# A change to a kernel

A Trainium2 kernel in raw Bass. Each change is traced through the code before it is run; then its result is given, and at the end why.

## The inputs

From the reference program:

~~~python
D_MODEL = 1024
BATCH = 1
SEQ = 512
DEPTH = 1
N_META = 16
D_CONV_GRP = D_MODEL
CONV_WIDTH = 3
CONV_HEADS = 8
SSD_HEADS = 16
SSD_HEAD_DIM = 64
D_SSD = SSD_HEADS * SSD_HEAD_DIM
SSD_GROUPS = 4
D_STATE = 128
SSD_CONV = 4
CHUNK = 128
D_MIX = D_CONV_GRP + D_SSD
SSD_XBC = D_SSD + 2 * SSD_GROUPS * D_STATE
D_IN_PROJ = 3 * D_CONV_GRP + D_SSD + SSD_XBC + SSD_HEADS
N_EXPERTS = 32
TOP_K = 4
D_FF = D_MODEL
SWIGLU_ALPHA = 1.702
SWIGLU_LIMIT = 7.0
MOE_BLOCK = 128
EPS = 1e-5
kernel_name = "hymba_conv_ssd_moe_layer"
_drawn_inputs = setup_inputs
def setup_inputs(seed: int = 0) -> dict:
    key = jax.random.key(seed)
    ks = jax.random.split(key, 24)
    f32 = jnp.float32
    nrm = lambda k, shp, s: jax.random.normal(k, shp, f32) * s
    dt = jnp.exp(jax.random.uniform(ks[9], (DEPTH, SSD_HEADS), f32)
                 * (jnp.log(0.1) - jnp.log(0.001)) + jnp.log(0.001))
    return {
        "x": nrm(ks[0], (BATCH, SEQ, D_MODEL), 1.0),
        "meta_tokens": nrm(ks[1], (N_META, D_MODEL), 1.0),
        "norm_mix_w": 1.0 + nrm(ks[2], (DEPTH, D_MODEL), 0.02),
        "w_in": nrm(ks[3], (DEPTH, D_MODEL, D_IN_PROJ), D_MODEL ** -0.5),
        "conv_short_w": nrm(ks[4], (DEPTH, CONV_WIDTH, D_CONV_GRP), CONV_WIDTH ** -0.5),
        "conv_norm_w": 1.0 + nrm(ks[5], (DEPTH, D_CONV_GRP), 0.02),
        "ssd_conv_w": nrm(ks[6], (DEPTH, SSD_CONV, SSD_XBC), SSD_CONV ** -0.5),
        "ssd_conv_b": nrm(ks[7], (DEPTH, SSD_XBC), 0.01),
        "ssd_dt_bias": dt + jnp.log(-jnp.expm1(-dt)),
        "ssd_a_log": jnp.log(jax.random.uniform(ks[8], (DEPTH, SSD_HEADS), f32, 1.0, 16.0)),
        "ssd_d": 1.0 + nrm(ks[10], (DEPTH, SSD_HEADS), 0.1),
        "ssd_norm_w": 1.0 + nrm(ks[11], (DEPTH, D_SSD), 0.02),
        "w_out": nrm(ks[12], (DEPTH, D_MIX, D_MODEL), D_MIX ** -0.5),
        "norm_ffn_w": 1.0 + nrm(ks[13], (DEPTH, D_MODEL), 0.02),
        "router_w": nrm(ks[14], (DEPTH, D_MODEL, N_EXPERTS), D_MODEL ** -0.5),
        "router_b": nrm(ks[15], (DEPTH, N_EXPERTS), 0.01),
        "w_gate_up": nrm(ks[16], (DEPTH, N_EXPERTS, D_MODEL, 2 * D_FF), D_MODEL ** -0.5),
        "b_gate_up": nrm(ks[17], (DEPTH, N_EXPERTS, 2 * D_FF), 0.01),
        "w_down": nrm(ks[18], (DEPTH, N_EXPERTS, D_FF, D_MODEL), D_FF ** -0.5),
        "b_down": nrm(ks[19], (DEPTH, N_EXPERTS, D_MODEL), 0.01),
        "norm_final_w": 1.0 + nrm(ks[20], (D_MODEL,), 0.02),
    }
def setup_inputs(seed=0):
    import zlib
    import numpy as np
    out = dict(_drawn_inputs(seed))
    spreads = {}
    factors = {'b_gate_up': 8.0, 'b_down': 8.0, 'norm_final_w': 2.946}
    for name, (base, spread) in spreads.items():
        noise = np.random.default_rng([zlib.crc32(name.encode()), seed]).standard_normal(out[name].shape)
        drawn = base * np.exp(spread * noise) if base else spread * noise
        out[name] = __import__('jax').numpy.asarray(drawn.astype(out[name].dtype))
    for name, factor in factors.items():
        out[name] = (out[name] * factor).astype(out[name].dtype)
    return out
~~~

## The kernel

This version passes the check below. Parts that the changes do not touch are left out, as marked.

~~~python
from contextlib import ExitStack
import numpy as np
import concourse.bass as bass
from concourse import mybir
F32 = mybir.dt.float32
F32R = mybir.dt.float32r
BF16 = mybir.dt.bfloat16
I32 = mybir.dt.int32
U32 = mybir.dt.uint32
ALU = mybir.AluOpType
ACT = mybir.ActivationFunctionType
AX_X = mybir.AxisListType.X
ds = bass.ds
P = 128
D = 1024
KC = D // P
META = 16
SEQ = 512
LEN = META + SEQ
TT = SEQ // P
HEADS, HD = 16, 64
GROUPS = 4
PER_GROUP = HEADS // GROUPS
XBC_TILES = 16
EXPERTS, TOPK = 32, 4
EPS = 1e-5
ALPHA, LIMIT = 1.702, 7.0
BLOCK = 96
BLOCKS_MAX = -(-SEQ // BLOCK)
CAPACITY = BLOCKS_MAX * BLOCK
# ... lines 31 to 39 stand in the diff
PAR = {}
_n = 0
# ... lines 42 to 46 left out
class Steps:
    def __init__(self, eng, sem):
        self.eng, self.sem, self.before, self.n = eng, sem, 0, 0
    def done(self, ins):
        ins.then_inc(self.sem, 1)
        self.n += 1
    def settled(self):
        self.eng.wait_ge(self.sem, self.before + self.n)
    def enter(self, i, per):
        self.start, self.per = self.before + self.n, per
        self.before, self.n = i * per + self.start, 0
# ... lines 58 to 64 stand in the diff
            return ctx.enter_context(nc.semaphore(name))
        def sb(name, shape, dt=F32):
            return ctx.enter_context(nc.sbuf_tensor(name, shape, dt))
        acs_d = nc.dram_tensor("acs_scratch", [TT, HEADS, P], F32).ap()
# ... lines 69 to 78 stand in the diff
        w_hi = sb("w_hi", [P, 2, KC * P], F32R)
        w_lo = sb("w_lo", [P, 2, KC * P], F32R)
# ... lines 81 to 88 stand in the diff
            n = int(np.prod(shape))
            v = region[:, at:at + n]
            if len(shape) == 2:
                v = v.rearrange("p (a b) -> p a b", a=shape[0])
            if len(shape) == 3:
                v = v.rearrange("p (a b c) -> p a b c", a=shape[0], b=shape[1])
            return v
# ... lines 96 to 118 left out
        h2 = view(reg_a, 0, TT, D)
        w_ffn, w_fin = view(reg_k, 0, D), view(reg_k, D, D)
# ... lines 121 to 127 stand in the diff
        logit = view(reg_a, 4864, EXPERTS)
        flag = view(reg_a, 4928, EXPERTS, BLOCKS_MAX - 1)
        cum = view(reg_a, 5120, EXPERTS * (BLOCKS_MAX - 1))
        hit = view(reg_a, 5312, EXPERTS * (BLOCKS_MAX - 1))
        hit2 = view(reg_a, 5504, EXPERTS * (BLOCKS_MAX - 1))
# ... lines 133 to 148 stand in the diff
        wdt = sb("wdt", [P, KC * HEADS])
        dtk = sb("dtk", [P, (TT + 1) * 80])
        dec = sb("dec", [P, HEADS])
        ident = sb("ident", [P, P])
# ... lines 153 to 171 left out
        pos_f = sb("pos_f", [P, TT * TOPK])
        pos_i = sb("pos_i", [P, TT * TOPK], U32)
# ... lines 174 to 182 stand in the diff
        w_in = [sem(f"w_in{s}") for s in range(SLOTS)]
        consts = sem("consts")
# ... lines 185 to 189 left out
        tile_done, free_a, free_b = sem("tile_done"), sem("free_a"), sem("free_b")
# ... lines 191 to 201 left out
        yz_ready, group_done, ys_ready = sem("yz_ready"), sem("group_done"), sem("ys_ready")
# ... lines 203 to 205 left out
        wout_used = sem("wout_used")
        n2T_done, n2T_ready, logit_done, top_ready, gate_e, m_ready = (
# ... lines 208 to 218 stand in the diff
            [sem(f"yk_in{n}") for n in range(3)], sem("o_sum"), sem("o_ms"), sem("o_ready"), sem("out_out"))
        yk_half = [sem("yk_half_first"), sem("yk_half_last")]
# ... lines 221 to 224 left out
        B_TILES, B_USES = 6, 8
        TD_B = XBC_TILES
        TD_C = TD_B + B_USES * TT
# ... lines 228 to 233 left out
        LAST_TILE = [2, 3, 4, 5, 6, 7, 0, 1]
# ... lines 235 to 247 stand in the diff
            return par[:, ds(PAR[name] + at, n)]
        block = ctx.enter_context(nc.Block())
        @block.sync
        def _(sp):
            for n in range(4):
                sp.dma_start(nT[:, 2 * n:2 * n + 2, :], xT_d[:, 2 * n:2 * n + 2, :]).then_inc(xT_in[n], 16)
                if n == 0:
                    sp.dma_start(par[:, :], par_d).then_inc(par_in, 16)
            sp.dma_start(slot(0)[:, 0:KC * 256], win_d[0]).then_inc(w_in[0], 16)
            sp.dma_start(wdt[:, :], wdt_d).then_inc(par_in, 16)
            sp.dma_start(slot(1)[:, 0:KC * 256], win_d[1]).then_inc(w_in[1], 16)
            sp.dma_start(rw[:, :], rw_d).then_inc(router_in, 16)
            sp.dma_start(rb[:, :], rb_d).then_inc(router_in, 16)
            def hold(sem, value):
                sp.wait_ge(sem, value)
                sp.sem_inc(sp_passed, 1)
# ... lines 264 to 287 left out
            for s in range(4):
                if s < 3:
                    sp.wait_ge(wl_ready, WT_B + B_TILES * (TT - 1) + 4 + s)
                sp.dma_start(slot(s)[:, 0:KC * 256], win_d[8 + 3 * TT + s]).then_inc(w_in[s], 16)
            sp.wait_ge(y_done, TT)
            def wout(r, s):
                sp.dma_start(slot(s)[:, 0:2 * D], wout_d[r]).then_inc(w_in[s], 16)
# ... lines 295 to 300 left out
            sp.dma_start(reg_k[:, :], rows_d).then_inc(rows_in, 16)
# ... lines 302 to 307 stand in the diff
            for m in range(TT):
                sp.wait_ge(n2_ready, m + 1)
                sp.dma_start(n2_d[m * P:(m + 1) * P, :], n2b[:, m % 2, :]).then_inc(n2_out[m % 2], 16)
                if m + 2 < TT:
                    sp.dma_start(x_res[:, m % 2, :], xrow_d[(m + 2) * P:(m + 3) * P, :]).then_inc(x_res_in[m % 2], 16)
                if m == 2:
                    for n in range(8):
# ... lines 315 to 317 left out
                        else:
                            q = n % SLOTS
                            sp.dma_start(slot(q), moe_d[0, q]).then_inc(w_in[q], 16)
# ... lines 321 to 323 left out
            sp.dma_start(blocks[0:1, 2 * EXPERTS:2 * LIST],
# ... lines 325 to 353 stand in the diff
                    for hf in range(2):
                        sp.dma_start(yk[:, 2 * hf:2 * hf + 2, :], rows[:, 2 * hf:2 * hf + 2, :]
                                     ).then_inc(yk_in[0] if hf == 0 else yk_half[m // (TT - 1)], 16)
            for m in range(TT):
                sp.wait_ge(o_ready, m + 1)
                sp.dma_start(out_d[m * P:(m + 1) * P, :], o_sb[m]).then_inc(out_out, 16)
            sp.wait_ge(out_out, 16 * TT)
        @block.gpsimd
        def _(pool):
# ... lines 363 to 367 left out
            steps.done(g.memset(ones_bf[:, :], 1.0))
# ... lines 369 to 374 stand in the diff
            g.affine_select(out=mask[:, :], in_=mask[:, :], compare_op=ALU.is_ge, fill=0.0, base=0,
                            pattern=[[1, P]], channel_multiplier=-1).then_inc(consts, 1)
            g.affine_select(out=lt_bf[:, :], in_=ones_bf[:, :], compare_op=ALU.is_gt, fill=0.0, base=0,
                            pattern=[[1, P]], channel_multiplier=-1).then_inc(consts, 1)
# ... lines 379 to 386 left out
            g.iota(v3[:, :, :, 0], pattern=[[P, TT], [0, TOPK]], base=0, channel_multiplier=1).then_inc(consts, 1)
            g.iota(v3[:, :, :, 1], pattern=[[P, TT], [SEQ, TOPK]], base=0, channel_multiplier=1).then_inc(consts, 1)
            b2 = blocks[:, 0:2 * EXPERTS].rearrange("p (e t) -> p e t", t=2)
            g.iota(b2[:, :, 0], pattern=[[CAPACITY, EXPERTS]], base=0, channel_multiplier=0).then_inc(consts, 1)
            g.iota(b2[:, :, 1], pattern=[[1, EXPERTS]], base=0, channel_multiplier=0).then_inc(consts, 1)
            pool.dma_start(table_d.rearrange("(p r) t -> p (r t)", p=P), pad_tile).then_inc(table_filled, 16)
            def hold(*waits):
                for sem, value in waits:
                    pool.wait_ge(sem, value)
                pool.sem_inc(pool_passed, 1)
            pool.wait_ge(xbc_ready, XBC_TILES)
            g.tensor_copy(chunk, xbc[:, :, META:META + P]).then_inc(chunk_ready, 1)
            with pool.Fori(1, TT) as i:
                hold((state_ready, i + 1))
                g.tensor_copy(chunk, xbc[:, :, ds(i * P + META, P)]).then_inc(chunk_ready, 1)
            pool.wait_ge(table_filled, 16)
            pool.wait_ge(consts, 12)
            for m in range(TT):
# ... lines 405 to 408 left out
                for k in range(TOPK):
                    c = m * TOPK + k
                    g.indirect_dma_start(out=table_d, out_offset=bass.IndirectOffsetOnAxis(ap=pos_i[:, c:c + 1], axis=0),
                                         in_=val[:, 2 * c:2 * c + 2], in_offset=None).then_inc(table_out, 16)
            steps.settled()
            pool.wait_ge(table_out, 16 * TT * TOPK)
            for s in n2_out:
                pool.wait_ge(s, 16 * TT // 2)
            def gather():
# ... lines 418 to 442 stand in the diff
            a = nc.scalar
# ... lines 444 to 451 left out
            for c in range(KC):
                act.wait_ge(norm_ready, c + 1)
                a.copy(n_hi[:, c, :], nT[:, c, :]).then_inc(nh_ready, 1)
            def split(n, done, s, t, here=None):
                if here is not None:
                    act.wait_ge(w_in[s], here)
                if done is not None:
                    act.wait_ge(tile_done, done)
# ... lines 460 to 469 left out
            for c in range(TT + 1):
                lo, hi = (0, META) if c == 0 else (META + (c - 1) * P, META + c * P)
                a.activation(t3[0:HEADS, lo:hi], t2[0:HEADS, lo:hi], ACT.Exp, scale=-1.0,
                             bias=t2[0:HEADS, hi - 1:hi]).then_inc(wend_e, 1)
# ... lines 474 to 529 left out
            for k in range(KC):
# ... lines 531 to 545 left out
                if g >= 2:
                    act.wait_ge(ys_ready, 2 * g - 2)
# ... lines 548 to 551 left out
            def root(m):
                act.wait_ge(h2_ready, m + 1)
                a.activation(junk, h2[:, m, :], ACT.Square, accum_out=small[:, m:m + 1]).then_inc(h2_ss, 1)
                act.wait_ge(rs_raw, GROUPS + 1 + m)
                a.activation(small[:, m:m + 1], small[:, m:m + 1], ACT.Sqrt).then_inc(rs_root, 1)
            def route(m):
                act.wait_ge(n2T_done, m + 1)
                act.wait_ge(logit_done, m)
                a.copy(n2T.rearrange("p c t -> p (c t)"),
                       bank[:, 2 * m:2 * m + 2, :].rearrange("p a b -> p (a b)")).then_inc(n2T_ready, 1)
# ... lines 562 to 567 stand in the diff
            root(2)
            route(1)
            route(2)
            root(3)
# ... lines 572 to 612 stand in the diff
                a.activation(junk, o_sb[m], ACT.Square, accum_out=small[:, m:m + 1]).then_inc(h2_ss, 1)
# ... lines 614 to 616 left out
        def _(dve):
# ... lines 618 to 620 left out
            def rooted(base=None):
                roots[0] += 1
                dve.wait_ge(rs_root, roots[0] if base is None else base)
# ... lines 624 to 661 left out
            for c in range(TT + 1):
                lo, hi = (0, META) if c == 0 else (META + (c - 1) * P, META + c * P)
# ... lines 664 to 690 left out
            v.tensor_tensor(xw[0:META, :, :], bank[0:META, 4:6, :].rearrange("p a (h d) -> p (a h) d", d=HD),
                            dtk[0:META, 32:48].unsqueeze(2).to_broadcast([META, HEADS, HD]), ALU.mult).then_inc(meta_x, 1)
            dve.wait_ge(meta_done, 1)
            v.tensor_copy(state.rearrange("p h d -> p (h d)"),
# ... lines 695 to 700 stand in the diff
                    return i * 4 + FREE0 + n
# ... lines 702 to 855 left out
            def place(m):
# ... lines 857 to 861 left out
                steps.settled()
                pm = pos_f[:, m * TOPK:(m + 1) * TOPK]
# ... lines 864 to 869 stand in the diff
            residual(2)
# ... lines 871 to 892 left out
            for n, what in enumerate((blk_base, blk_expert)):
                steps.done(v.tensor_tensor(hit2, hit, what[:, :], ALU.mult))
# ... lines 895 to 901 stand in the diff
                    c = m * TOPK + k
                    if k == 0:
                        ins = v.tensor_scalar(gm[:, m, :], onehot[:, c, :], gates[:, c:c + 1], None, ALU.mult)
                    else:
                        ins = v.scalar_tensor_tensor(gm[:, m, :], onehot[:, c, :], gates[:, c:c + 1], gm[:, m, :],
                                                     ALU.mult, ALU.add)
# ... lines 908 to 947 stand in the diff
                b = 2 * (m % 2)
                v.tensor_tensor(h2[:, m, :], h2[:, m, :], bank[:, b:b + 2, :].rearrange("p a b -> p (a b)"), ALU.add
# ... lines 950 to 977 left out
        def _(pe):
            mm = nc.tensor.matmul
            def wtile(s, c, t):
                return slot(s)[:, (t * KC + c) * P:(t * KC + c + 1) * P]
# ... lines 982 to 1010 left out
            for c in range(TT + 1):
                lo, hi = (0, META) if c == 0 else (META + (c - 1) * P, META + c * P)
# ... lines 1013 to 1028 left out
            with pe.Fori(0, TT) as i:
# ... lines 1030 to 1067 left out
                for t in range(2):
                    pe.wait_ge(sq_ready, i * 2 + (KC + 1 + t))
                    pe.wait_ge(free[t], i * 4 + FREE0 + 3)
                    mm(pair(t, 0, SEQ), ones[:, :], sqb[:, t, 0:SEQ], start=True, stop=True).then_inc(tile_done, 1)
# ... lines 1072 to 1078 left out
            for k in range(KC):
# ... lines 1080 to 1082 left out
                pe.wait_ge(free[k % 2], FREE_C + k // 2)
                for c in range(KC):
# ... lines 1085 to 1090 stand in the diff
            pe.wait_ge(state_ready, TT + 1)
# ... lines 1092 to 1100 left out
            def wout_here(r):
                pe.wait_ge(w_in[WOUT_SLOT[r]], 16 * WOUT_USE[r])
# ... lines 1103 to 1165 left out
            pe.sem_inc(out_done, 1)
# ... lines 1167 to 1169 left out
            def x_transposes(n):
                pe.wait_ge(x_in, n * 16)
# ... lines 1172 to 1174 left out
                ins.then_inc(xtr_done, 1)
            pe.wait_ge(gm_ready, 1)
            for m in range(TT):
# ... lines 1178 to 1205 stand in the diff
                if m >= 2:
                    pe.wait_ge(bias_added, m - 1)
# ... lines 1208 to 1211 left out
def kernel(**inputs):
# ... lines 1213 to 1233 left out
    w_in = a["w_in"][0]
# ... lines 1235 to 1239 left out
    win = np.stack([tiled(np.concatenate([w_in[:, m:m + P], w_in[:, n:n + P]], axis=1)) for m, n in pairs])
    wdt = chunks(w_in[:, 6 * D:6 * D + HEADS]).reshape(P, -1)
# ... lines 1242 to 1258 stand in the diff
    args = [nc.dram_tensor(k, x.shape, mybir.dt.from_np(x.dtype), kind="ExternalInput").ap() for k, x in arrays.items()]
    out = nc.dram_tensor("out_0", (SEQ, D), F32, kind="ExternalOutput").ap()
# ... lines 1261 to 1263 left out
~~~

## The check

Each version is built for the chip and then run in the instruction-level simulator with its race detector on. The run must end, and the outputs must be finite and agree with the reference within bounds. A version can fail by a data race, a semaphore race, a deadlock, NaN or inf, wrong values, a read of memory that it has not written, or a refusal by the build. The simulator fills memory that was never written with NaN and refuses most reads of bytes that still belong to an earlier tile.

## Change 1, to the kernel above

~~~diff
--- before.py
+++ after.py
@@ -31,9 +31,14 @@
 LIST = 2 * EXPERTS
 PAD = 4096
 GU, DN = 8, 4
-PIECE = KC * 256 + 4
-SPLIT_AFTER = [(), (), (), (), (0,), (1, 2), (3,), ()]
+PIECE = KC * 256
 PIECES = GU + DN
+BUFFERS = 3
+POOL_PIECES = (5, 10)
+N_POOL = len(POOL_PIECES)
+N_DVE = PIECES - N_POOL
+FF_HALF = 512
+DUMP = TOPK * SEQ
 SLOTS = 6
 HALF = LEN // 2
 CHALF = (SEQ + 4) // 2
@@ -58,7 +63,7 @@
     def leave(self, times):
         assert self.n == self.per, (self.n, self.per)
         self.before, self.n = self.start + self.per * times, 0
-def build(nc, xT_d, xrow_d, par_d, wdt_d, win_d, wout_d, rows_d, rw_d, rb_d, moe_d, bd_d, out_d):
+def build(nc, xT_d, xrow_d, par_d, wdt_d, win_d, wout_d, rows_d, rw_d, rb_d, moe_d, bgu_d, bd_d, out_d):
     ctx = ExitStack()
     with ctx:
         def sem(name):
@@ -69,10 +74,13 @@
         n2_d = nc.dram_tensor("n2_scratch", [SEQ, D], F32).ap()
         table_d = nc.dram_tensor("slot_table", [EXPERTS * CAPACITY, 2], I32).ap()
         list_d = nc.dram_tensor("block_list", [EXPERTS, 2], I32).ap()
-        yk_d = nc.dram_tensor("expert_rows", [TOPK * SEQ, D], F32).ap()
+        yk_d = nc.dram_tensor("expert_rows", [DUMP + BLOCK, D], F32).ap()
         ring = sb("ring", [P, SLOTS * PIECE])
         reg_a = sb("reg_a", [P, XBC_TILES * LEN])
-        reg_vcs = sb("reg_vcs", [P, (2 + 2 * KC) * SEQ])
+        with nc.sbuf_tensor("reg_vcs", [P, (2 + 2 * KC) * SEQ], F32) as reg_vcs:
+            pass
+        moe_r = sb("moe_r", [P, 3200], F32R)
+        moe_f = sb("moe_f", [P, (2 + 2 * KC) * SEQ - 3200])
         reg_v, reg_cs = reg_vcs[:, 0:2 * SEQ], reg_vcs[:, 2 * SEQ:]
         n_hi = sb("n_hi", [P, KC, LEN], F32R)
         n_lo = sb("n_lo", [P, KC, LEN], F32R)
@@ -81,8 +89,10 @@
         reg_k = sb("reg_k", [P, XBC_TILES * P])
         reg_x = sb("reg_x", [P, 2 * D])
         reg_b = sb("reg_b", [P, 2 * D])
-        reg_t = sb("reg_t", [P, 2 * 532])
-        reg_q = sb("reg_q", [P, 2 * LEN])
+        with nc.sbuf_tensor("reg_tq", [P, 2 * 532 + 2 * LEN], F32) as reg_tq:
+            pass
+        bias_r = sb("bias_r", [P, 2 * 532 + 2 * LEN], F32R)
+        reg_t, reg_q = reg_tq[:, 0:2 * 532], reg_tq[:, 2 * 532:]
         def slot(s):
             return ring[:, s * PIECE:(s + 1) * PIECE]
         def view(region, at, *shape):
@@ -121,7 +131,7 @@
         x_res = view(reg_x, 0, 2, D)
         n2b = view(reg_b, 0, 2, D)
         n2T = view(reg_v, 0, KC, P)
-        junk = view(reg_q, 0, D)
+        junk = view(reg_a, 7360, D)
         onehot = view(reg_a, 4096, TT * TOPK, EXPERTS)
         posb = view(reg_a, 4608, TT, EXPERTS)
         picked = view(reg_a, 4736, TOPK, EXPERTS)
@@ -133,16 +143,15 @@
         gm = view(reg_a, 5696, TT, EXPERTS)
         b_down = view(reg_a, 5824, D)
         gT = view(reg_a, 6848, TT, P)
-        xg = view(reg_cs, 0, D)
-        xT = view(reg_cs, 1024, KC, BLOCK)
-        actT = view(reg_cs, 1792, KC, BLOCK)
-        DOWN_N, DOWN_BUFFERS = 3, 5
-        n_parts = [t[:, :, :].rearrange("p c l -> p (c l)") for t in (n_hi, n_lo)]
-        act_hi, act_lo = (view(t, DOWN_N * D, KC, BLOCK) for t in n_parts)
-        glu = view(reg_cs, 3328, 2, BLOCK)
-        lin = view(reg_cs, 3520, 2, BLOCK)
-        sig = view(reg_cs, 3712, 2, BLOCK)
-        y_sb = view(reg_cs, KC * SEQ, D)
+        xg = view(moe_f, 0, D)
+        y_sb = view(moe_f, 1024, D)
+        glu, sig, lin, actv = (view(moe_f, 2048 + n * FF_HALF, FF_HALF) for n in range(4))
+        x_hi, x_lo, act_hi, act_lo = (view(moe_r, n * KC * BLOCK, KC, BLOCK) for n in range(4))
+        sel = view(moe_r, 4 * KC * BLOCK, BLOCK)
+        bias_raw = reg_tq[0:64, 0:2 * D]
+        bias_hl = bias_r[0:64, 0:2 * D]
+        parts = [[t[:, :, :].rearrange("p c l -> p (c l)") for t in pair_] for pair_ in ((n_hi, w_hi), (n_lo, w_lo))]
+        wp_hi, wp_lo = ([part[0][:, 0:2 * D], part[0][:, 2 * D:4 * D], part[1][:, 0:2 * D]] for part in parts)
         yk = view(ring, 0, 3 * TOPK, D)
         o_sb = [view(r, n * D, D) for r in (reg_b, reg_x) for n in range(2)]
         par = sb("par", [P, PAR_W])
@@ -174,9 +183,11 @@
         val = sb("val", [P, TT * TOPK * 2], I32)
         more_f = sb("more_f", [P, 4])
         more_i = sb("more_i", [P, 4], I32)
-        blocks = sb("blocks", [P, 2 * LIST + 2], I32)
+        blocks = sb("blocks", [P, 2 * LIST + 6], I32)
         idx_next = sb("idx_next", [P, 2], I32)
         idx_now = sb("idx_now", [P, 2], I32)
+        idx_prev = sb("idx_prev", [P, 2], I32)
+        sel_of = sb("sel_of", [P, EXPERTS])
         bank = ctx.enter_context(nc.psum_tensor("bank", [P, 8, 512], F32))
         xT_in = [sem(f"xT_in{n}") for n in range(4)]
         par_in, rows_in, router_in = sem("par_in"), sem("rows_in"), sem("router_in")
@@ -208,11 +219,16 @@
             sem("n2T_done"), sem("n2T_ready"), sem("logit_done"), sem("top_ready"), sem("gate_e"), sem("m_ready"))
         rank_done, pos_ready, table_out, list_ready, list_out, list_in = (
             sem("rank_done"), sem("pos_ready"), sem("table_out"), sem("list_ready"), sem("list_out"), sem("list_in"))
-        idx_in, idx_moved, x_in, xtr_done, xT_ready = (
-            sem("idx_in"), sem("idx_moved"), sem("x_in"), sem("xtr_done"), sem("xT_ready"))
-        gu_done, gu_free, sig_ready, act_ready = sem("gu_done"), sem("gu_free"), sem("sig_ready"), sem("act_ready")
-        ah_ready, al_ready, dh_ready, dl_ready = sem("ah_ready"), sem("al_ready"), sem("dh_ready"), sem("dl_ready")
-        d_done, y_ready, y_out = sem("d_done"), sem("y_ready"), sem("y_out")
+        idx_in, idx_moved, x_in, xtr_done, xh_ready, xT_ready = (
+            sem("idx_in"), sem("idx_moved"), sem("x_in"), sem("xtr_done"), sem("xh_ready"), sem("xT_ready"))
+        sel_base, sel_ready, bias_in, bias_temp, bias_ready = (
+            sem("sel_base"), sem("sel_ready"), sem("bias_in"), sem("bias_temp"), sem("bias_ready"))
+        hi_ready, lo_dve, lo_pool, hi_used, piece_used = (
+            sem("hi_ready"), sem("lo_dve"), sem("lo_pool"), sem("hi_used"), sem("piece_used"))
+        gu_free, glu_ready, sig_ready, act_ready = (
+            sem("gu_free"), sem("glu_ready"), sem("sig_ready"), sem("act_ready"))
+        atr_done, ah_ready, al_ready = sem("atr_done"), sem("ah_ready"), sem("al_ready")
+        y_ready, y_out, y_room = sem("y_ready"), sem("y_out"), sem("y_room")
         bd_in, gm_ready, gmT_done, gmT_ready, bias_done, bias_added = (
             sem("bd_in"), sem("gm_ready"), sem("gmT_done"), sem("gmT_ready"), sem("bias_done"), sem("bias_added"))
         yk_in, o_sum, o_ms, o_ready, out_out = (
@@ -235,13 +251,10 @@
         HELD = [11, 11, 6, 2, 2, 2]
         Z_AT = [(0, 0), (1, 0), (0, 1), (1, 1), (2, 0), (2, 1), (3, 0), (3, 1)]
         Z_USE = [9, 9, 5, 1]
-        def down(kind, c):
-            b = c % DOWN_BUFFERS
-            if b >= DOWN_N:
-                return (w_hi, w_lo)[kind][:, b - DOWN_N, :]
-            return n_parts[kind][:, b * D:(b + 1) * D]
-        def down_piece(c):
-            return slot((GU + c // 2) % SLOTS)[:, c % 2 * D:(c % 2 + 1) * D]
+        def dve_count(q):
+            return sum(n not in POOL_PIECES for n in range(q + 1))
+        def pool_count(q):
+            return sum(n in POOL_PIECES for n in range(q + 1))
         def pair(k, hf, n):
             return bank[:, 2 * (k % 2) + hf, 0:n]
         def col(name, at, n=1):
@@ -302,6 +315,9 @@
             for m in range(2):
                 sp.dma_start(x_res[:, m, :], xrow_d[m * P:(m + 1) * P, :]).then_inc(x_res_in[m], 16)
             sp.dma_start(b_down[0:EXPERTS, :], bd_d).then_inc(bd_in, 16)
+            sp.wait_ge(ys_ready, 2 * GROUPS)
+            for n in range(2):
+                sp.dma_start(bias_raw[n * EXPERTS:(n + 1) * EXPERTS, :], bgu_d).then_inc(bias_in, 16)
             for r in (6, 7):
                 sp.wait_ge(wout_used, r - 5)
                 wout(r, WOUT_SLOT[r])
@@ -325,29 +341,29 @@
                          list_d.rearrange("(o q) t -> o (q t)", o=1)).then_inc(list_in, 16)
             def pieces(j, e, first):
                 for q in range(first, PIECES):
-                    if q >= SLOTS:
-                        hold(gu_free, j * GU + q - SLOTS + 1)
-                    elif q < 2:
-                        hold(gu_free, j * GU - 1 + q)
+                    back, before = (j, q - SLOTS) if q >= SLOTS else (j - 1, q + PIECES - SLOTS)
+                    if before in POOL_PIECES:
+                        hold(lo_pool, back * N_POOL + pool_count(before))
                     else:
-                        hold(dl_ready, j * KC - KC + 2 * (q - 1))
+                        hold(lo_dve, back * N_DVE + dve_count(before))
                     sp.dma_start(slot(q % SLOTS), moe_d[ds(e, 1), q].rearrange("o p w -> (o p) w")
                                  ).then_inc(w_in[q % SLOTS], 16)
             pieces(0, 0, SLOTS)
             with sp.Fori(1, EXPERTS) as j:
                 pieces(j, j, 0)
             sp.wait_ge(list_in, 16)
-            n_blocks = sp.value_load(blocks[0:1, 2 * LIST:2 * LIST + 1], min_val=EXPERTS, max_val=LIST - 1)
+            n_blocks = sp.value_load(blocks[0:1, 2 * LIST + 4:2 * LIST + 5], min_val=EXPERTS, max_val=LIST - 1)
             with sp.If(n_blocks > EXPERTS):
                 with sp.Fori(EXPERTS, n_blocks) as j:
                     e = sp.value_load(blocks[0:1, ds(2 * j + 1, 1)], min_val=0, max_val=EXPERTS - 1)
                     pieces(j, e, 0)
-            hold(dl_ready, n_blocks * KC)
-            hold(y_out, n_blocks * 16)
+            hold(lo_dve, n_blocks * N_DVE)
+            hold(lo_pool, n_blocks * N_POOL)
+            hold(y_out, n_blocks * 16 + 16)
             for m in range(TT):
                 if m >= 3:
                     sp.wait_ge(o_sum, m - 2)
-                rows = yk_d.rearrange("(k t) d -> t k d", k=TOPK)[m * P:(m + 1) * P]
+                rows = yk_d[0:DUMP].rearrange("(k t) d -> t k d", k=TOPK)[m * P:(m + 1) * P]
                 if 0 < m < TT - 1:
                     sp.dma_start(yk[:, m % 3 * TOPK:(m % 3 + 1) * TOPK, :], rows).then_inc(yk_in[m % 3], 16)
                 else:
@@ -369,6 +385,7 @@
             steps.done(g.memset(pk[:, :], 0.0))
             steps.done(g.memset(pad_tile, PAD))
             steps.done(g.memset(blocks[:, :], 0))
+            steps.done(g.iota(idx_prev[:, :], pattern=[[0, 2]], base=DUMP, channel_multiplier=1))
             steps.settled()
             g.affine_select(out=ident[:, :], in_=ident[:, :], compare_op=ALU.not_equal, fill=1.0, base=0,
                             pattern=[[-1, P]], channel_multiplier=1).then_inc(consts, 1)
@@ -418,25 +435,46 @@
                 g.indirect_dma_start(out=xg[0:BLOCK, :], out_offset=None, in_=n2_d,
                                      in_offset=bass.IndirectOffsetOnAxis(ap=idx_next[0:BLOCK, 0:1].bitcast(U32), axis=0),
                                      bounds_check=SEQ - 1, oob_is_err=False).then_inc(x_in, 16)
+            def scatter():
+                g.indirect_dma_start(out=yk_d, in_=y_sb[0:BLOCK, :], in_offset=None,
+                                     out_offset=bass.IndirectOffsetOnAxis(ap=idx_prev[0:BLOCK, 1:2].bitcast(U32), axis=0),
+                                     bounds_check=DUMP + BLOCK - 1, oob_is_err=False).then_inc(y_out, 16)
             pool.dma_start(idx_next[0:BLOCK, :], table_d[0:BLOCK, :]).then_inc(idx_in, 16)
             pool.wait_ge(idx_in, 16)
             gather()
             pool.wait_ge(list_in, 16)
-            n_blocks = pool.value_load(blocks[0:1, 2 * LIST:2 * LIST + 1], min_val=EXPERTS, max_val=LIST - 1)
+            n_blocks = pool.value_load(blocks[0:1, 2 * LIST + 4:2 * LIST + 5], min_val=EXPERTS, max_val=LIST - 1)
+            pool.wait_ge(sel_base, 1)
+            g.tensor_copy(sel[0:64, :], sel_of[0:64, 0:1].to_broadcast([64, BLOCK])).then_inc(sel_ready, 1)
+            pool.wait_ge(x_in, 16)
+            steps.done(g.tensor_copy(idx_now[0:BLOCK, :], idx_next[0:BLOCK, :]))
+            steps.settled()
+            pool.sem_inc(y_room, 1)
             with pool.Fori(0, n_blocks) as j:
-                hold((x_in, j * 16 + 16))
-                g.tensor_copy(idx_now[0:BLOCK, :], idx_next[0:BLOCK, :]).then_inc(idx_moved, 1)
-                hold((idx_moved, j + 1))
+                def low(q):
+                    hold((hi_ready, j * PIECES + q + 1), (piece_used, j * PIECES + q + 1))
+                    g.tensor_tensor(wp_lo[q % BUFFERS], slot(q % SLOTS), wp_hi[q % BUFFERS].bitcast(F32), ALU.subtract
+                                    ).then_inc(lo_pool, 1)
                 base = pool.value_load(blocks[0:1, ds(2 * j + 2, 1)], min_val=0, max_val=EXPERTS * CAPACITY - BLOCK)
                 pool.dma_start(idx_next[0:BLOCK, :], table_d[ds(base, BLOCK), :]).then_inc(idx_in, 16)
                 hold((idx_in, j * 16 + 32), (xtr_done, j + 1))
                 gather()
                 hold((y_ready, j + 1))
-                g.indirect_dma_start(out=yk_d, in_=y_sb[0:BLOCK, :], in_offset=None,
-                                     out_offset=bass.IndirectOffsetOnAxis(ap=idx_now[0:BLOCK, 1:2].bitcast(U32), axis=0),
-                                     bounds_check=TOPK * SEQ - 1, oob_is_err=False).then_inc(y_out, 16)
-                hold((y_out, j * 16 + 16))
-            hold((x_in, n_blocks * 16 + 16))
+                scatter()
+                hold((hi_used, j * PIECES + BUFFERS + 1))
+                e = pool.value_load(blocks[0:1, ds(2 * j + 3, 1)], min_val=0, max_val=EXPERTS - 1)
+                g.tensor_copy(sel[0:64, :], sel_of[0:64, ds(e, 1)].to_broadcast([64, BLOCK])).then_inc(sel_ready, 1)
+                hold((y_out, j * 16 + 16), (x_in, j * 16 + 32))
+                pool.sem_inc(y_room, 1)
+                g.tensor_copy(idx_prev[0:BLOCK, :], idx_now[0:BLOCK, :]).then_inc(idx_moved, 1)
+                hold((idx_moved, j * 2 + 1))
+                g.tensor_copy(idx_now[0:BLOCK, :], idx_next[0:BLOCK, :]).then_inc(idx_moved, 1)
+                for q in POOL_PIECES:
+                    low(q)
+                hold((idx_moved, j * 2 + 2))
+            hold((y_ready, n_blocks + 1))
+            scatter()
+            hold((y_out, n_blocks * 16 + 16))
         @block.scalar
         def _(act):
             steps = Steps(act, act_steps)
@@ -562,6 +600,11 @@
                 act.wait_ge(top_ready, m + 1)
                 a.activation(gates[:, m * TOPK:(m + 1) * TOPK], top[:, 0:TOPK], ACT.Exp, bias=small[:, 4:5],
                              accum_out=small[:, 5:6]).then_inc(gate_e, 1)
+            act.wait_ge(bias_in, 32)
+            act.wait_ge(piece_used, BUFFERS)
+            a.copy(wp_hi[0][0:64, :], bias_raw).then_inc(bias_temp, 1)
+            act.wait_ge(bias_temp, 1)
+            a.copy(bias_hl[0:EXPERTS, :], wp_hi[0][0:EXPERTS, :].bitcast(F32)).then_inc(bias_ready, 1)
             root(0)
             root(1)
             route(0)
@@ -572,41 +615,45 @@
             route(3)
             def x_transposed(n):
                 act.wait_ge(xtr_done, n)
-                for hf in range(2):
-                    ins = a.copy(xT[:, 4 * hf:4 * hf + 4, :].rearrange("p c t -> p (c t)"),
-                                 bank[:, 6 + hf, 0:4 * BLOCK])
-                ins.then_inc(xT_ready, 1)
+                a.copy(x_hi.rearrange("p (a c) t -> p a (c t)", a=2), bank[:, 6:8, 0:4 * BLOCK]).then_inc(xh_ready, 1)
+            def y_evict(count):
+                act.wait_ge(piece_used, count * PIECES - PIECES + BUFFERS)
+                act.wait_ge(y_room, count)
+                a.copy(y_sb[0:BLOCK, :], bank[0:BLOCK, 4:6, :].rearrange("p a b -> p (a b)")).then_inc(y_ready, 1)
             act.wait_ge(gmT_done, 1)
             a.copy(gT[0:EXPERTS].rearrange("p m t -> p (m t)"), bank[0:EXPERTS, 5, :]).then_inc(gmT_ready, 1)
             x_transposed(1)
             act.wait_ge(list_in, 16)
-            n_blocks = act.value_load(blocks[0:1, 2 * LIST:2 * LIST + 1], min_val=EXPERTS, max_val=LIST - 1)
+            n_blocks = act.value_load(blocks[0:1, 2 * LIST + 4:2 * LIST + 5], min_val=EXPERTS, max_val=LIST - 1)
             with act.Fori(0, n_blocks) as j:
                 def high(q):
-                    act.wait_ge(act_ready, j * GU + q + 1)
-                    a.copy(act_hi[:, q, :], actT[:, q, :]).then_inc(ah_ready, 1)
-                def weights_high(c):
-                    s = (GU + c // 2) % SLOTS
-                    act.wait_ge(w_in[s], j * 32 + 16 * (HELD[s] + 2))
-                    if c >= DOWN_BUFFERS:
-                        act.wait_ge(d_done, j * KC + c - DOWN_BUFFERS + 1)
-                    a.copy(down(0, c), down_piece(c)).then_inc(dh_ready, 1)
-                for q in range(GU):
-                    act.wait_ge(gu_free, j * GU + q + 1)
-                    a.activation(sig[:, q % 2, :], glu[:, q % 2, :], ACT.Sigmoid, scale=ALPHA).then_inc(sig_ready, 1)
-                    if q >= 1:
-                        high(q - 1)
-                    for c in SPLIT_AFTER[q]:
-                        weights_high(c)
-                high(GU - 1)
-                weights_high(4)
+                    act.wait_ge(w_in[q % SLOTS], j * 32 + 16 * (HELD[q % SLOTS] + 1 + q // SLOTS))
+                    act.wait_ge(piece_used, j * PIECES + q + 1)
+                    a.copy(wp_hi[q % BUFFERS], slot(q % SLOTS)).then_inc(hi_ready, 1)
+                def gate(h):
+                    act.wait_ge(glu_ready, j * 2 + h + 1)
+                    a.activation(sig[0:BLOCK, :], glu[0:BLOCK, :], ACT.Sigmoid, scale=ALPHA).then_inc(sig_ready, 1)
+                def act_transposed(h):
+                    act.wait_ge(atr_done, j * 2 + h + 1)
+                    a.copy(act_hi[:, 4 * h:4 * h + 4, :].rearrange("p c t -> p (c t)"), bank[:, 6 + h, 0:4 * BLOCK]
+                           ).then_inc(ah_ready, 1)
+                high(0)
+                high(1)
+                y_evict(j + 1)
+                for q in range(2, 6):
+                    high(q)
+                gate(0)
+                high(6)
+                high(7)
+                act_transposed(0)
+                high(8)
+                high(9)
+                gate(1)
+                high(10)
+                act_transposed(1)
+                high(11)
                 x_transposed(j + 2)
-                for c in range(5, KC):
-                    weights_high(c)
-                act.wait_ge(d_done, j * KC + KC)
-                for hf in range(2):
-                    ins = a.copy(y_sb[0:BLOCK, hf * 512:(hf + 1) * 512], bank[0:BLOCK, 4 + hf, :])
-                ins.then_inc(y_ready, 1)
+            y_evict(n_blocks + 1)
             a.activation(small[:, 7:8], ones[:, 0:1], ACT.Sqrt).then_inc(rs_root, 1)
             for m in range(TT):
                 act.wait_ge(o_sum, m + 1)
@@ -695,6 +742,8 @@
                           bank[:, 4:6, :].rearrange("p a b -> p (a b)")).then_inc(state_ready, 1)
             dve.wait_ge(table_filled, 16)
             dve.wait_ge(consts, 12)
+            v.tensor_tensor(sel_of[0:64, :], ident[0:64, 0:EXPERTS], ident[0:64, EXPERTS:2 * EXPERTS], ALU.add
+                            ).then_inc(sel_base, 1)
             with dve.Fori(0, TT) as i:
                 steps.enter(i, 12)
                 def freed(n):
@@ -864,6 +913,9 @@
                 steps.done(v.tensor_reduce(pm, picked, AX_X, ALU.add))
                 steps.settled()
                 v.tensor_copy(pos_i[:, m * TOPK:(m + 1) * TOPK], pm).then_inc(pos_ready, 1)
+            dve.wait_ge(bias_temp, 1)
+            v.tensor_tensor(bias_hl[EXPERTS:64, :], bias_raw[EXPERTS:64, :], wp_hi[0][EXPERTS:64, :].bitcast(F32),
+                            ALU.subtract).then_inc(bias_ready, 1)
             residual(0)
             residual(1)
             choose(0)
@@ -895,7 +947,7 @@
                 steps.settled()
                 steps.done(v.tensor_reduce(more_f[:, n:n + 1], hit2, AX_X, ALU.add))
                 steps.settled()
-            steps.done(v.tensor_copy(blocks[0:1, 2 * LIST:2 * LIST + 1], more_f[0:1, 2:3]))
+            steps.done(v.tensor_copy(blocks[0:1, 2 * LIST + 4:2 * LIST + 5], more_f[0:1, 2:3]))
             v.tensor_copy(more_i[:, 0:2], more_f[:, 0:2]).then_inc(list_ready, 1)
             for k in range(TOPK):
                 for m in range(TT):
@@ -908,40 +960,49 @@
                 steps.done(ins)
                 steps.settled()
             dve.sem_inc(gm_ready, 1)
+            def x_low(n):
+                dve.wait_ge(xh_ready, n)
+                v.tensor_tensor(x_lo.rearrange("p (a c) t -> p a (c t)", a=2), bank[:, 6:8, 0:4 * BLOCK],
+                                x_hi.rearrange("p (a c) t -> p a (c t)", a=2).bitcast(F32), ALU.subtract
+                                ).then_inc(xT_ready, 1)
+            dve.sem_inc(gu_free, 2)
+            x_low(1)
             dve.wait_ge(list_in, 16)
-            n_blocks = dve.value_load(blocks[0:1, 2 * LIST:2 * LIST + 1], min_val=EXPERTS, max_val=LIST - 1)
+            n_blocks = dve.value_load(blocks[0:1, 2 * LIST + 4:2 * LIST + 5], min_val=EXPERTS, max_val=LIST - 1)
             with dve.Fori(0, n_blocks) as j:
-                steps.enter(j, 2 * GU)
+                steps.enter(j, 2)
                 def low(q):
-                    dve.wait_ge(ah_ready, j * GU + q + 1)
-                    v.tensor_tensor(act_lo[:, q, :], actT[:, q, :], act_hi[:, q, :].bitcast(F32), ALU.subtract
-                                    ).then_inc(al_ready, 1)
-                def weights_low(c):
-                    dve.wait_ge(dh_ready, j * KC + c + 1)
-                    v.tensor_tensor(down(1, c), down_piece(c), down(0, c).bitcast(F32), ALU.subtract).then_inc(dl_ready, 1)
-                for q in range(GU):
-                    bias = slot(q % SLOTS)[:, KC * 256:KC * 256 + 2]
-                    dve.wait_ge(gu_done, j * GU + q + 1)
-                    if q >= 2:
-                        dve.wait_ge(act_ready, j * GU + q - 1)
-                    v.tensor_scalar(glu[:, q % 2, :], bank[:, q % 2, 0:BLOCK], bias[:, 0:1], LIMIT, ALU.add, ALU.min)
-                    v.tensor_scalar(lin[:, q % 2, :], bank[:, q % 2, BLOCK:2 * BLOCK], bias[:, 1:2], LIMIT,
-                                    ALU.add, ALU.min).then_inc(gu_free, 1)
-                    dve.wait_ge(gu_free, j * GU + q + 1)
-                    steps.done(v.tensor_scalar(lin[:, q % 2, :], lin[:, q % 2, :], -LIMIT, 1.0, ALU.max, ALU.add))
-                    dve.wait_ge(sig_ready, j * GU + q + 1)
-                    steps.done(v.tensor_tensor(glu[:, q % 2, :], glu[:, q % 2, :], sig[:, q % 2, :], ALU.mult))
+                    dve.wait_ge(hi_ready, j * PIECES + q + 1)
+                    dve.wait_ge(piece_used, j * PIECES + q + 1)
+                    v.tensor_tensor(wp_lo[q % BUFFERS], slot(q % SLOTS), wp_hi[q % BUFFERS].bitcast(F32), ALU.subtract
+                                    ).then_inc(lo_dve, 1)
+                def swiglu(h):
+                    dve.wait_ge(piece_used, j * PIECES + 4 * h + 4 + BUFFERS)
+                    v.tensor_scalar(glu[0:BLOCK, :], bank[0:BLOCK, 2 * h, :], LIMIT, None, ALU.min).then_inc(glu_ready, 1)
+                    v.tensor_scalar(lin[0:BLOCK, :], bank[0:BLOCK, 2 * h + 1, :], -LIMIT, LIMIT, ALU.max, ALU.min
+                                    ).then_inc(gu_free, 1)
+                    dve.wait_ge(gu_free, j * 2 + h + 3)
+                    steps.done(v.scalar_tensor_tensor(lin[0:BLOCK, :], lin[0:BLOCK, :], 1.0, glu[0:BLOCK, :],
+                                                      ALU.add, ALU.mult))
                     steps.settled()
-                    v.tensor_tensor(actT[:, q, :], glu[:, q % 2, :], lin[:, q % 2, :], ALU.mult).then_inc(act_ready, 1)
-                    if 1 <= q < GU - 1:
-                        low(q - 1)
-                    for c in SPLIT_AFTER[q]:
-                        weights_low(c)
-                low(GU - 2)
-                weights_low(4)
-                low(GU - 1)
-                for c in range(5, KC):
-                    weights_low(c)
+                    dve.wait_ge(sig_ready, j * 2 + h + 1)
+                    v.tensor_tensor(actv[0:BLOCK, :], lin[0:BLOCK, :], sig[0:BLOCK, :], ALU.mult).then_inc(act_ready, 1)
+                def act_low(h):
+                    dve.wait_ge(ah_ready, j * 2 + h + 1)
+                    v.tensor_tensor(act_lo[:, 4 * h:4 * h + 4, :].rearrange("p c t -> p (c t)"), bank[:, 6 + h, 0:4 * BLOCK],
+                                    act_hi[:, 4 * h:4 * h + 4, :].rearrange("p c t -> p (c t)").bitcast(F32),
+                                    ALU.subtract).then_inc(al_ready, 1)
+                for q in range(5):
+                    low(q)
+                swiglu(0)
+                low(6)
+                act_low(0)
+                for q in range(7, 10):
+                    low(q)
+                swiglu(1)
+                act_low(1)
+                low(11)
+                x_low(j + 2)
                 steps.leave(n_blocks)
             for m in range(TT):
                 dve.wait_ge(bias_done, m + 1)
@@ -1085,6 +1146,9 @@
                     ins = mm3(pair(k, 0, SEQ), k, c, META, SEQ)
                 ins.then_inc(tile_done, 1)
             group_squares(2)
+            pe.wait_ge(tile_done, TD_C + KC)
+            pe.sem_inc(hi_used, BUFFERS)
+            pe.sem_inc(piece_used, BUFFERS)
             pe.wait_ge(free_a, FREE_C + 4)
             pe.wait_ge(free_b, FREE_C + 4)
             pe.wait_ge(y_free, TT)
@@ -1178,28 +1242,65 @@
                 ins = nc.tensor.transpose(bank[0:EXPERTS, 5, m * P:(m + 1) * P], gm[:, m, :], ident[:, :])
             ins.then_inc(gmT_done, 1)
             pe.wait_ge(list_in, 16)
-            n_blocks = pe.value_load(blocks[0:1, 2 * LIST:2 * LIST + 1], min_val=EXPERTS, max_val=LIST - 1)
+            n_blocks = pe.value_load(blocks[0:1, 2 * LIST + 4:2 * LIST + 5], min_val=EXPERTS, max_val=LIST - 1)
             x_transposes(1)
+            pe.wait_ge(bias_ready, 2)
             with pe.Fori(0, n_blocks) as j:
+                def products(q, x, w, u, stop):
+                    for hf in range(2):
+                        if q < GU:
+                            c, out = q % 4 * 2 + u, bank[0:BLOCK, q // 4 * 2 + hf, :]
+                            first = False
+                        else:
+                            c, out = (q - GU) * 2 + u, bank[0:BLOCK, 4 + hf, :]
+                            first = c == 0 and x is act_hi and w is wp_hi
+                        ins = mm(out, x[:, c, :], w[q % BUFFERS][:, u * D + hf * 512:u * D + (hf + 1) * 512],
+                                 start=first, stop=stop)
+                    return ins
+                def piece(q, between=None):
+                    hi, lo = (x_hi, x_lo) if q < GU else (act_hi, act_lo)
+                    pe.wait_ge(hi_ready, j * PIECES + q + 1)
+                    for u in range(2):
+                        products(q, hi, wp_hi, u, False)
+                        ins = products(q, lo, wp_hi, u, False)
+                        if u == 0 and between is not None:
+                            between()
+                    ins.then_inc(hi_used, 1)
+                    if q in POOL_PIECES:
+                        pe.wait_ge(lo_pool, j * N_POOL + pool_count(q))
+                    else:
+                        pe.wait_ge(lo_dve, j * N_DVE + dve_count(q))
+                    for u in range(2):
+                        ins = products(q, hi, wp_lo, u, q in (3, 7, 11) and u == 1)
+                    ins.then_inc(piece_used, 1)
+                    return ins
+                def act_transposes(h):
+                    pe.wait_ge(act_ready, j * 2 + h + 1)
+                    for c in range(4):
+                        ins = nc.tensor.transpose(bank[:, 6 + h, c * BLOCK:(c + 1) * BLOCK],
+                                                  actv[0:BLOCK, c * P:(c + 1) * P], ident[0:BLOCK, 0:BLOCK])
+                    ins.then_inc(atr_done, 1)
                 pe.wait_ge(xT_ready, j + 1)
-                for q in range(GU):
-                    pe.wait_ge(w_in[q % SLOTS], j * 32 + 16 * (HELD[q % SLOTS] + 1 + q // SLOTS))
-                    if q >= 2:
-                        pe.wait_ge(gu_free, j * GU + q - 1)
-                    for t in range(2):
-                        for c in range(KC):
-                            ins = mm(bank[:, q % 2, t * BLOCK:(t + 1) * BLOCK], wtile(q % SLOTS, c, t), xT[:, c, :],
-                                     start=c == 0, stop=c == KC - 1)
-                    ins.then_inc(gu_done, 1)
+                pe.wait_ge(sel_ready, j + 1)
+                pe.wait_ge(gu_free, j * 2 + 2)
+                for b in range(4):
+                    h, hf = b // 2, b % 2
+                    mm(bank[0:BLOCK, b, :], sel[0:64, :], bias_hl[:, hf * D + h * 512:hf * D + (h + 1) * 512],
+                       start=True, stop=False)
+                for q in range(4):
+                    piece(q)
+                for q in range(4, 6):
+                    piece(q)
+                act_transposes(0)
+                for q in range(6, 8):
+                    piece(q)
+                pe.wait_ge(al_ready, j * 2 + 1)
+                piece(8)
+                piece(9, lambda: act_transposes(1))
+                pe.wait_ge(al_ready, j * 2 + 2)
+                piece(10)
                 x_transposes(j + 2)
-                for c in range(KC):
-                    pe.wait_ge(al_ready, j * GU + c + 1)
-                    pe.wait_ge(dl_ready, j * KC + c + 1)
-                    for n, (x, kind) in enumerate(((act_hi, 0), (act_hi, 1), (act_lo, 0))):
-                        for hf in range(2):
-                            ins = mm(bank[0:BLOCK, 4 + hf, :], x[:, c, :], down(kind, c)[:, hf * 512:(hf + 1) * 512],
-                                     start=c == 0 and n == 0, stop=c == KC - 1 and n == 2)
-                    ins.then_inc(d_done, 1)
+                piece(11)
             pe.wait_ge(gmT_ready, 1)
             pe.wait_ge(bd_in, 16)
             for m in range(TT):
@@ -1242,17 +1343,15 @@
     wout = a["w_out"][0].reshape(8, 2, P, D).transpose(0, 2, 1, 3).reshape(8, P, 2 * D)
     rows = np.broadcast_to(np.concatenate([a["norm_ffn_w"][0], a["norm_final_w"]]), (P, 2 * D))
     moe = np.zeros((EXPERTS, PIECES, P, PIECE), np.float32)
-    wgu = a["w_gate_up"][0].reshape(EXPERTS, KC, P, 2, GU, P)
-    moe[:, :GU, :, :KC * 256].reshape(EXPERTS, GU, P, 2, KC, P)[...] = wgu.transpose(0, 4, 2, 3, 1, 5)
-    bgu = a["b_gate_up"][0].reshape(EXPERTS, 2, GU, P)
-    moe[:, :GU, :, KC * 256:KC * 256 + 2] = bgu.transpose(0, 2, 3, 1)
+    wgu = a["w_gate_up"][0].reshape(EXPERTS, 4, 2, P, 2, 2, 512)
+    moe[:, :GU].reshape(EXPERTS, 2, 4, P, 2, 2, 512)[...] = wgu.transpose(0, 5, 1, 3, 2, 4, 6)
     wdn = a["w_down"][0].reshape(EXPERTS, DN, 2, P, D)
-    moe[:, GU:, :, :2 * D].reshape(EXPERTS, DN, P, 2, D)[...] = wdn.transpose(0, 1, 3, 2, 4)
+    moe[:, GU:].reshape(EXPERTS, DN, P, 2, D)[...] = wdn.transpose(0, 1, 3, 2, 4)
     arrays = {
         "xT": chunks(tokens.T), "xrow": x, "par": par, "wdt": wdt, "w_in": win, "w_out": wout, "rows": rows,
         "router_w": chunks(a["router_w"][0]).reshape(P, -1),
         "router_b": np.broadcast_to(a["router_b"][0], (P, EXPERTS)), "moe": moe,
-        "b_down": a["b_down"][0],
+        "b_gate_up": a["b_gate_up"][0], "b_down": a["b_down"][0],
     }
     arrays = {f"in_{k}": np.ascontiguousarray(x) for k, x in arrays.items()}
     nc = bacc.Bacc("TRN2", target_bir_lowering=False, num_devices=1)
~~~

### Trace

1. The diff in order.
 - Constants: `PIECE` is 2048, with new `BUFFERS`, `POOL_PIECES`, `DUMP`. `yk_d` gains 96 rows.
 - `reg_vcs` and `reg_tq` are released and overlaid by `moe_r`, `moe_f`, `bias_r`. `junk` moves to `reg_a` 7360.
 - New views: `x_hi`, `x_lo`, `act_hi`, `act_lo`, `sel`, `actv`, `wp_hi`, `wp_lo`. New tensors: `idx_prev`, `sel_of`. The count moves to `blocks` 132.
 - Semaphores are replaced. SP gets a bias load and new slot holds.
 - Pool gets the delayed scatter, selector and two low pieces. ACT gets the bias split, high pieces, gates and `y_evict`. DVE gets the low pieces and `swiglu`.
 - PE swaps operands: tokens are stationary, banks 0-3 gate/up, 4-5 down, 6-7 transposes. The host layout changes.

2. Space and overlays. `moe_r` 3200 plus `moe_f` 6016 is 9216, the size of `reg_vcs`. `bias_r` and `reg_tq` are both 2120. `sel` ends at 3168 and `actv` at 4096. The ring loses 96 bytes per partition; `blocks`, `idx_prev`, `sel_of` add 152. Growth is 56 bytes. `yk` needs 12288 floats and the ring has 6*2048 = 12288. `junk` ends at 8384 of 8448, and `gT` ends at 7360.

3. Host layout. `w_gate_up` rows split as (4, 2, P) and columns as (part, half, 512). `transpose(0, 5, 1, 3, 2, 4, 6)` gives half, q%4, P, u, part, 512. PE uses `c = q % 4 * 2 + u`, bank `q // 4 * 2 + hf`, and column `u * D + hf * 512`. These agree. Bias column `hf*D + h*512` agrees. The `bgu_d` argument sits between `moe` and `b_down`, as in `arrays`.

4. Bias value. `sel_of` row p is 1 at p%32. The copied column selects rows e and e+32. ACT rounds raw rows into `wp_hi[0]`, then writes rows 0-31. DVE writes raw minus rounded at 32-63, with output and both SBUF inputs starting in one quadrant. ACT's overwrite touches rows 0-31 only, after `bias_temp`. PE waits `bias_ready` 2.

5. Accumulation. The Trainium skill's PSUM page says a starting matmul clears the bits of its whole bank and quadrants. Banks 0-3 each start once, in the bias matmul at N=512. Banks 4 and 5 start at q=8, u=0, on the hi-hi product only. `x is act_hi and w is wp_hi` compares the very objects that `piece` passes. No second start hits an open group.

6. Weight buffers. With N = 12j+q, `piece_used` starts at 3, and rewriting buffer N%3 waits N+1, which is use of piece N-3. Trip 0: q=0..2 need 1..3, already there; q=3 needs 4, piece 0 used. Because 12%3 = 0, trip 1 q=0 needs 13, piece 9. DVE and Pool lows wait the same values.

7. Slots. For q=11, before=5 and `lo_pool` must reach 2j+1. For q=10, before=4 and `lo_dve` must reach 10j+5. For q=4, before is piece 10 of j-1, so the pool value is 2j. A low follows its high, so both slot readers are done. ACT waits `w_in` with the same `HELD` formula PE used.

8. Could the four engines lock? PE pieces 0-3 need DVE lows 0-3. `swiglu(0)` waits `12j+7`, pieces 0-3 used, and `gate(0)` follows high(5), which needs piece 2. Piece 5 needs Pool low(5). Pool gets there through `y_ready` (after high(1)), `hi_used` 12j+4 (piece 0), and `x_in`, whose gather was issued earlier. PE piece 7 needs DVE low(7) after `act_low(0)`, whose transposes follow piece 5. `swiglu(1)` needs piece 7. High(10) follows gate(1) and needs piece 7 only. High(11) needs piece 8. `x_transposes(j+2)` uses a gather from this trip. No cycle appears.

9. Banks 6-7. `act_transposes(0)` follows `xT_ready`, where ACT and DVE have both read x. The second set goes to bank 7. The next x transpose follows `al_ready` 2j+2, which chains after both ACT copies. Banks 0-3 await `gu_free` 2j+2. Bank 4-5 writes at piece 8 wait high(8), after `y_evict` in ACT's FIFO, while `y_evict` waits all 12j earlier uses.

10. SwiGLU. After `gu_free` 2j+h+3, both `glu` and `lin` are written, `lin` being the later DVE operation. (lin+1)*glu*sigmoid matches the old formula. Rewriting `actv` for half 1 waits for piece 7, after the half-0 transposes on PE. DVE performs two steps per trip, matching `enter(j, 2)`.

11. Scatter. Trip 0 sends old contents of banks 4-5 to rows 2048..2143, within the bound 2143 and never read by `yk_d[0:DUMP]`. The route copy for m=2 had read 1024 columns from banks 4-5, so they are written and finite by then. Trip 1 uses block 0's indices; the final scatter uses block n-1's. `y_room` is raised only after `y_out` 16(j+1). Index copies in the loop wait for both gather and scatter. PAD 4096 is still out of bounds and skipped. A skipped `xg` row now retains bytes at old offset 3200; their writer is in omitted lines.

12. Selector and count. The rewrite of `sel` waits `hi_used` 12j+4, piece 0 after the bias matmul. The last expert index is 2*62+3 = 127. Count cell 132 is inside width 134 and outside the list DMA, which ends at 128.

13. Earlier owners. `x_hi` overlays `n2T`, but `xtr_done` follows the logits on PE. The bias temporary overlays `n_hi`; phase C's tiles are awaited before `piece_used` 3. Is `n_hi` still read in the output projection then? Those lines are left out. SP also waits `ys_ready` 8 before output weights 6 and 7; whether DVE reaches 8 without them is in omitted lines too. Nothing printed shows a failure in either place.

14. Weighing. The printed handshakes, extents and operand layouts close. The riskiest new access is the early write to `wp_hi[0][0:64, :]`; `pe.wait_ge(tile_done, TD_C + KC)` before the increment of `piece_used` closes its printed part. The new `ys_ready` wait is the other residual risk. The forecast is a pass, with uncertainty from omitted output-projection lines.

Verdict before the run: it passes the check (chance of passing: 68 in 100).

### Result

The version passed the check. It also gave the right result on a Trainium2 chip.

## Why change 1 passed

A near version failed with a data race:

~~~text
RaceCondition: Single-core race (core 0)
WRITE(n_hi) without proper synchronization with prior op READ(n_hi) which is DVE instruction #497, but this WRITE is only synchronized with DVE instructions through #496.
Prior Instruction I-2274 : DVE TensorTensor wait:S[piece_used]>=R[DVE_tmp_2270] out=[dt.float32r@n_lo_set:[[4224, 128], [1, 2048]]] in=[dt.float32@ring_set:[[12288, 128], [1, 2048]], dt.float32@n_hi_set:[[4224, 128], [1, 2048]]] op=AluOpType.subtract  update:S[lo_dve]++1
Current Instruction I-1179 : ACT TensorCopy wait:S[hi_used]>=R[Activation_tmp_1176] out=[dt.float32r@n_hi_set:[[4224, 128], [1, 2048]]] in=[dt.float32@ring_set+6144:[[12288, 128], [1, 2048]]]  update:S[hi_ready]++1
~~~

From that version to this one (the hunks that bear on the fault; 7 others are left out):

~~~diff
--- before.py
+++ after.py
@@ -629,5 +629,5 @@
                 def high(q):
                     act.wait_ge(w_in[q % SLOTS], j * 32 + 16 * (HELD[q % SLOTS] + 1 + q // SLOTS))
-                    act.wait_ge(hi_used, j * PIECES + q + 1)
+                    act.wait_ge(piece_used, j * PIECES + q + 1)
                     a.copy(wp_hi[q % BUFFERS], slot(q % SLOTS)).then_inc(hi_ready, 1)
                 def gate(h):
~~~

The easiest break is reuse of `wp_hi`. In the piece loop each buffer has two readers: PE's products, and the subtraction in `low` on DVE or Pool. This version's `high` waits `piece_used` at `j * PIECES + q + 1`. Beyond the three initial credits, PE raises that semaphore only after waiting `lo_dve` or `lo_pool` and finishing the `wp_lo` products, so it covers both readers.

The near version waited `hi_used`, raised after the `wp_hi` products and before PE waits for the low part. It proves nothing about the `low` of that same piece. The message fits pieces 0 and 3 of trip 0, though its offsets alone would also fit pieces 6 and 9, which use the same slots and buffer:
- The prior read, I-2274, takes ring offset 0 and `n_hi`, and writes `n_lo` at 0. `low(0)` has these operands, and so does `low(6)`.
- The write, I-1179, takes ring+6144 = 3*2048 into `n_hi`. `high(3)` has these operands, and so does `high(9)`; both use buffer 0.

For q=3 the value is 4: three initial credits plus piece 0. On `hi_used` that can come before `low(0)` has read; on `piece_used` it cannot. The rule, that a rewrite must be ordered after every reader, comes from the code and the message. The seven other hunks are not printed; the message names only this read and this write.

The trace in hindsight. The forecast was right. Step 6 decided it, with the right count, but spoke only of "use of piece N-3" and never named `low` as a second reader of `wp_hi`.

Step 11 is false in "`y_room` is raised only after `y_out` 16(j+1)": the first raise stands before the loop with no `y_out` wait, harmless because no scatter precedes it.

Step 8 is false in "needs piece 7 only": `high(10)` also waits `w_in[4]`.

Steps 11 and 13 left doubts on omitted lines (skipped `xg` rows, `n_hi` in the output projection, the `ys_ready` 8 wait). The pass settles them for the checked run, and the chip result was right too.

To carry over. When a split operand's buffer is recycled across engines, list every reader, including the engine that subtracts the rounded part, and check that the semaphore gating the rewrite is raised after all of them.
